# A change to a kernel

A Trainium2 kernel in Tile for eight cores. Each change is traced through the code before it is run; then its result is given, and at the end why.

## The inputs

From the reference program:

~~~python
D_MODEL = 2048
BATCH = 1
SEQ = 256
DEPTH = 4
GRID_W = 64
CTX_LEN = 256
N_MIXERS = 3
D_BRANCH = D_MODEL
NORM_EPS = 1e-6
FOURIER_GROUPS = 8
HEAD_DIM = 64
N_HEADS = D_BRANCH // HEAD_DIM
N_KV_HEADS = 4
GQA_GROUP = N_HEADS // N_KV_HEADS
WINDOW = 128
BLOCK = 128
BAND = 3 * BLOCK
ROPE_BASE = 10000.0
ATTN_SCALE = HEAD_DIM ** -0.5
NEG_INF = -1e30
ATTN_IN = (N_HEADS + 2 * N_KV_HEADS) * HEAD_DIM + D_BRANCH
CONV_WIDTH = 31
N_FOURIER_LAYERS = (DEPTH + 2) // 3
N_ATTN_LAYERS = (DEPTH + 1) // 3
N_CONV_LAYERS = DEPTH // 3
kernel_name = 'hybrid_fourier_window_conformer_dit'
_drawn_inputs = setup_float32
def setup_float32(seed: int = 0) -> dict:
    key = jax.random.key(0)
    ks = jax.random.split(key, 20)
    f32 = jnp.float32
    def nrm(k, shape, s):
        return jax.random.normal(k, shape, f32) * s
    d, e = D_MODEL, D_BRANCH
    return {
        'x': nrm(ks[0], (BATCH, SEQ, d), 1.0),
        'c': nrm(ks[1], (BATCH, d), 1.0),
        'ctx': nrm(ks[2], (BATCH, CTX_LEN, d), 1.0),
        'c_ctx': nrm(ks[3], (d,), 1.0),
        'norm_g': 1.0 + nrm(ks[4], (DEPTH, d), 0.05),
        'ada_w': nrm(ks[5], (DEPTH, d, 3 * d), 0.5 * d ** -0.5),
        'ada_b': nrm(ks[6], (DEPTH, 3 * d), 0.02),
        'four_w_in': nrm(ks[7], (N_FOURIER_LAYERS, d, 2 * e), d ** -0.5),
        'four_w_out': nrm(ks[8], (N_FOURIER_LAYERS, e, d), e ** -0.5),
        'attn_w_in': nrm(ks[9], (N_ATTN_LAYERS, d, ATTN_IN), d ** -0.5),
        'attn_sink': nrm(ks[10], (N_ATTN_LAYERS, N_HEADS), 0.5),
        'attn_w_out': nrm(ks[11], (N_ATTN_LAYERS, e, d), e ** -0.5),
        'conv_w_in': nrm(ks[12], (N_CONV_LAYERS, d, 3 * e), d ** -0.5),
        'conv_dw_w': nrm(ks[13], (N_CONV_LAYERS, CONV_WIDTH, e), CONV_WIDTH ** -0.5),
        'conv_dw_b': nrm(ks[14], (N_CONV_LAYERS, e), 0.02),
        'conv_ln_g': 1.0 + nrm(ks[15], (N_CONV_LAYERS, e), 0.05),
        'conv_ln_b': nrm(ks[16], (N_CONV_LAYERS, e), 0.02),
        'conv_w_out': nrm(ks[17], (N_CONV_LAYERS, e, d), e ** -0.5),
        'final_g': 1.0 + nrm(ks[18], (d,), 0.05),
    }
def setup_float32(seed=0):
    import zlib
    import numpy as np
    out = dict(_drawn_inputs(seed))
    spreads = {}
    factors = {'ctx': 4.026,
     'norm_g': 3.09,
     'ada_b': 2.86,
     'attn_sink': 64.0,
     'conv_dw_b': 8.0,
     'conv_ln_g': 7.604,
     'conv_ln_b': 25.312}
    for name, (base, spread) in spreads.items():
        noise = np.random.default_rng([zlib.crc32(name.encode()), seed]).standard_normal(out[name].shape)
        drawn = base * np.exp(spread * noise) if base else spread * noise
        out[name] = __import__('jax').numpy.asarray(drawn.astype(out[name].dtype))
    for name, factor in factors.items():
        out[name] = (out[name] * factor).astype(out[name].dtype)
    return out
def setup_inputs():
    return {k: jnp.asarray(v).astype(jnp.bfloat16) for k, v in setup_float32(0).items()}
~~~

## The kernel

This version passes the check below. Parts that the changes do not touch are left out, as marked.

~~~python
import numpy as np
import ml_dtypes
import concourse.bass as bass
from concourse import mybir
BF = mybir.dt.bfloat16
F32 = mybir.dt.float32
FR = mybir.dt.float32r
AF = mybir.ActivationFunctionType
ALU = mybir.AluOpType
AX = mybir.AxisListType
G = [list(range(8))]
D = 2048
T = 256
EPS = 1e-6
# ... lines 15 to 63 left out
def kernel(tc, ins, outs):
    nc = tc.nc
    v, act, gp, pe, sp = nc.vector, nc.scalar, nc.gpsimd, nc.tensor, nc.sync
# ... lines 67 to 75 left out
    I32 = mybir.dt.int32
# ... lines 77 to 84 left out
    ):
        def psa(shape=(128, 512), dt=F32):
            return ppa.tile(list(shape), dt, name="psa", tag="psa")
        def psb(shape=(128, 512), dt=F32):
            return ppb.tile(list(shape), dt, name="psb", tag="psb")
        def pso(shape=(128, 512), dt=F32):
            return ppo.tile(list(shape), dt, name="pso", tag="pso")
        def gt(name, shape, dt=BF):
# ... lines 93 to 102 left out
        XG0 = [full(XGx, T), full(XGc, T)]
        XG1 = [full(XGx, 258), full(XGc, 258)]
        XG2 = XG3 = halves(XGx, 130)
        YG0 = [full(YGx, T), full(YGc, T)]
        YG1 = YG2 = YG3 = halves(YGx, 128)
        OG = [YGc[:, h * 2048 : (h + 1) * 2048].rearrange("p (r f) -> p r f", r=8) for h in range(2)]
# ... lines 109 to 114 left out
        SS1 = [stat(f"ss1{s}", 2) for s in range(2)]
        SS2 = [stat(f"ss2{h}", 1) for h in range(2)]
        ST2 = [stat(f"st2{h}", 2) for h in range(2)]
        SS3 = [stat(f"ss3{h}", 1) for h in range(2)]
        SSF = [stat(f"ssf{h}", 1) for h in range(2)]
# ... lines 120 to 124 left out
        ):
            free_sems = list(cc.sems)
            def send(dst, src, pat):
                s = free_sems.pop(0)
                inc = cc.remote_dma_broadcast_einops(dst, src[:], remote_sem=s, repeat=pat)
                cc.wait_inc(s, inc, acquire=[dst])
            PK = "R p k f -> S p (R k) f"
# ... lines 132 to 146 left out
            fg_bf = per.tile([128, T], BF, name="fg_bf")
# ... lines 148 to 152 left out
            warm = per.tile([128, 1], F32, name="warm")
# ... lines 154 to 161 left out
            units = {}
# ... lines 163 to 166 left out
            def hold(unit, piece, inst):
                tc.add_manual_dep(pieces_of[unit][piece], inst.ins.name, SYNC, reason="the exchange goes ahead of this weight piece")
# ... lines 169 to 175 left out
            def load(name, w, base, pieces=4):
                t = wp.tile([128, 16, 256], BF, name=name, tag="w")
                src = w.rearrange("(k p) c -> p k c", p=128)
                n = 16 // pieces
                for i in range(pieces):
                    paced(name, t[:, i * n : (i + 1) * n, :], src[:, i * n : (i + 1) * n, off(base)])
                units[name] = t
# ... lines 183 to 191 left out
            load_ada(0, "sh")
            load("wz0", ins["four_w_in"][0], D)
            paced("cst", cst[:, 0:512].bitcast(F32), cs_d[:, :])
            load("wo0", ins["four_w_out"][0], 0)
            load_ada(0, "gt")
            load_ada(1, "sc")
            load_ada(1, "sh")
            wkv = per.tile([128, 16, 128], BF, name="wkv")
            asrc = ins["attn_w_in"][0].rearrange("(k p) c -> p k c", p=128)
            kvo = (pid // 2) * 64
            for i in range(2):
# ... lines 203 to 211 stand in the diff
            load_ada(2, "sc")
            load_ada(2, "sh")
            lags[0] = 3
            load("wo1", ins["attn_w_out"][0], 0)
            load("wg2", ins["conv_w_in"][0], D)
            load("wa2", ins["conv_w_in"][0], 0)
            load("wz2", ins["conv_w_in"][0], 2 * D)
            load_ada(2, "gt")
            load_ada(3, "sc")
            load_ada(3, "sh")
            load("wo2", ins["conv_w_out"][0], 0)
# ... lines 223 to 227 left out
            load("wo3", ins["four_w_out"][1], 0)
# ... lines 229 to 235 left out
            ones_r = per.tile([128, 128], FR, name="ones_r")
            csil = per.tile([128, 16, 32], BF, name="csil")
            shp = per.tile([128, 16, 32], BF, name="shp")
            gpad = per.tile([128, 2, T + 30], BF, name="gpad")
            v.memset(ones_bf[:], 1.0)
            v.tensor_copy(ones_r[:], ones_bf[:, 0:1].to_broadcast([128, 128]))
            v.memset(csil[:], 0.0)
            v.memset(shp[:], 0.0)
            v.memset(gpad[:], 0.0)
            vc = per.tile([128, 40], F32, name="vc")
            pt = psb((128, 32), BF)
            pe.transpose(pt[:], vec[:], eye[0:32, 0:32])
            cs32 = per.tile([128, 32], F32, name="cs32")
            act.activation(cs32[:], pt[:], AF.Silu)
            for i in range(2):
                hi, src = csil[:, :, i], cs32[:, 16 * i : 16 * i + 16]
                v.tensor_copy(hi, src)
                v.tensor_tensor(out=csil[:, :, 2 + i], in0=src, in1=hi, op=ALU.subtract)
            pt = psb((128, 32), BF)
# ... lines 255 to 257 left out
            AB = vc[:, 8:32].rearrange("p (l j k) -> p l j k", l=4, j=3)
# ... lines 259 to 261 left out
            xT = [per.tile([128, 2, T], F32, name="xTx"), per.tile([128, 2, T], F32, name="xTc")]
# ... lines 263 to 268 left out
            ada = {}
            def row_product(stat_cols, w, ev):
                pr = psb((128, 256))
                for k in range(16):
                    j = k % 4
                    pe.matmul(pr[32 * j : 32 * j + 32, :], stat_cols[:, k, :], w[:, k, :], start=(k < 4), stop=(k >= 12),
                              tile_position=(0, 32 * j))
                rows = sb.tile([128, 256], FR, name="rows", bufs=4)
# ... lines 277 to 281 left out
            def row_cols(rows):
                pc = psb((128, 2, 2))
                for h in range(2):
                    pe.matmul(pc[:, h, :], rows[:, h * 128 : (h + 1) * 128], SEL, start=True, stop=True)
                return pc
            def ada_rows(l, w, ev="v"):
                return row_product(csil, units[f"{w}{l}"], ev)
            def ada_fin(l, w, rows, streams=None):
                if isinstance(rows, tuple):
                    pc, t = rows
                else:
                    pc = row_cols(rows)
                    t = per.tile([128, 2, 2], F32, name=f"ada_{w}{l}")
                j = {"sh": 0, "sc": 1, "gt": 2}[w]
                bias = scb1[:, l, :] if w == "sc" else AB[:, l, j, :]
                if streams is None:
                    streams = (0,) if l > 1 or (l == 1 and w == "gt") else (0, 1)
                for s in streams:
                    v.tensor_tensor(out=t[:, s, :], in0=pc[:, :, s], in1=bias, op=ALU.add)
                    if w == "sc":
                        v.tensor_tensor(out=t[:, s, :], in0=t[:, s, :], in1=NG[:, l, :], op=ALU.mult)
                ada[(w, l)] = t
                return pc, t
            HALF = [slice(0, 128), slice(128, 256)]
            ALL = slice(0, T)
            def stat_cols(dst, sq, h):
                p = psb((128, 2))
# ... lines 309 to 351 stand in the diff
                p = pso((128, n * 128))
                for i, cv in enumerate(colvals):
                    v.tensor_scalar(out=dgt[:, i * 128 : (i + 1) * 128], in0=EYEF, scalar1=cv, scalar2=scale[i], op0=ALU.mult, op1=ALU.mult)
                pe.matmul(p[:], ones_r[:], dgt[:, 0 : n * 128], start=True, stop=True)
# ... lines 356 to 365 stand in the diff
            def bias_of(p, col, half=False):
                bt = sb.tile([128, 1], F32, name="bt", bufs=16)
                v.reduce_sum(out=bt[:], in_=p[:, col : col + 2], axis=AX.X)
                return bt
            def scaled(p, rstd):
                n = rstd.shape[-1]
                t = sb.tile([128, n], F32, name="scl", tag=f"scl{n}", bufs=7 if n == 256 else 4)
                v.tensor_tensor(out=t[:], in0=p[:, 0:n], in1=rstd, op=ALU.mult)
                return t
            def dft1(u, tb, uc, us):
                p = psa()
# ... lines 377 to 387 left out
            def four_y(uc, us, sz, tok, y):
                for b in range(2):
                    p = dft2(uc, us, b, tok)
                    i = v.tensor_tensor(out=y[:, b, :], in0=p[:], in1=sz[:, b, tok], op=ALU.mult)
                return i
# ... lines 393 to 399 left out
            def shift_cols(l, s, xm, n):
                sh = ada[("sh", l)][:, s, :]
                v.tensor_copy(xm[:, :, n], sh)
                v.tensor_tensor(out=xm[:, :, n + 1], in0=sh, in1=xm[:, :, n], op=ALU.subtract)
            def pre_x(l, s):
                a, g = ada[("sc", l + 1)], ada[("gt", l)]
                xa = sb.tile([128, 2, T], F32, name="xa", tag="xa")
                ga = sb.tile([128, 2], F32, name="ga")
# ... lines 408 to 420 left out
            def taps(a, b, eng):
                for i in range(a, b):
                    if eng is v:
                        v.tensor_scalar(out=dg[:, i // 2, i % 2, :], in0=eye, scalar1=dwc[:, i : i + 1], scalar2=None, op0=ALU.mult)
                    else:
                        act.mul(dg[:, i // 2, i % 2, :], eye, dwc[:, i : i + 1])
            def heat(n):
                p = psa()
                for _ in range(n):
                    pe.matmul(p[:, 0:384], eye, cb[:], start=True, stop=True)
            rows = ada_rows(0, "sc")
            pts = [stream_in(0)]
            pct = ada_fin(0, "sc", rows, (0,))
            pts.append(stream_in(1))
            xm = [msg(T), msg(T)]
            def mod0(s):
                for k in range(2):
                    i = v.tensor_scalar(out=xm[s][:, k, :], in0=pts[s][:, k, :], scalar1=ada[("sc", 0)][:, s, k : k + 1], scalar2=None, op0=ALU.mult)
# ... lines 439 to 444 stand in the diff
                sqs.append(sb.tile([128, 2, T], F32, name="sq", tag="xa")[:].bitcast(FR))
# ... lines 446 to 462 stand in the diff
            v.tensor_scalar(out=dwc[:], in0=pt[:], scalar1=0.5, scalar2=None, op0=ALU.mult)
# ... lines 464 to 471 stand in the diff
                sz0.append(act_tile(f"sz0{s}", "sz"))
                uc0.append(act_tile(f"uc0{s}", "uc"))
                us0.append(act_tile(f"us0{s}", "us"))
# ... lines 475 to 481 stand in the diff
            p0(1, 0)
            rows = ada_rows(0, "sh")
            taps(34, 44, v)
            p0(1, 1)
            ada_fin(0, "sh", rows)
            shm = sb.tile([128, 2, 4], BF, name="shm")
            sh = ada[("sh", 0)]
            v.tensor_copy(shm[:, :, 0:2], sh[:].rearrange("p s k -> p k s"))
            v.tensor_tensor(out=shm[:, :, 2:4], in0=sh[:].rearrange("p s k -> p k s"), in1=shm[:, :, 0:2], op=ALU.subtract)
            send(SHG[:], shm, PK)
            taps(44, 52, v)
            def z0(s, b):
                return scaled(proj(units["wz0"], b, XG0[s], T), rs0[:, s, :])
            v.tensor_copy(CS[:, 1, 0::2], CS[:, 0, 0::2])
            v.tensor_scalar(out=CS[:, 1, 1::2], in0=CS[:, 0, 1::2], scalar1=-1.0, scalar2=None, op0=ALU.mult)
            zt = [z0(0, 0)]
            v.tensor_copy(shp[:, :, 0:4], SHG[:])
            b0 = per.tile([128, 2, 2, 2], F32, name="b0")
            zt.append(z0(0, 1))
# ... lines 501 to 528 stand in the diff
            ada_fin(0, "gt", rg)
            ada_fin(1, "sc", r1)
            pre = [pre_x(0, s) for s in range(2)]
            ada_fin(1, "sh", r2)
# ... lines 533 to 538 stand in the diff
                p = proj(wo, b, yg, n)
                return lambda: (
                    v.scalar_tensor_tensor(out=xm[:, b, 0:n], in0=p[:], scalar=ga[:, b : b + 1], in1=xa[:, b, tok], op0=ALU.mult, op1=ALU.add),
                    v.scalar_tensor_tensor(out=xT[s][:, b, tok], in0=p[:], scalar=ada[("gt", l)][:, s, b : b + 1],
                                           in1=xT[s][:, b, tok], op0=ALU.mult, op1=ALU.add),
                )[0]
            wo0 = units["wo0"]
# ... lines 546 to 552 stand in the diff
            for h in range(2):
                i = stat_cols(ssm[:, h : h + 1], sq, h)
# ... lines 555 to 564 stand in the diff
                bt = bias_of(p, T)
                t = scaled(p, rs1[:, s, :])
# ... lines 567 to 579 stand in the diff
            V = per.tile([128, 4, 64], BF, name="V")
            def qproj(b, p):
                bt = bias_of(p, T)
                t = scaled(p, rs1[:, 0, :])
                act.activation(qb[:, b, :], t[:], AF.Identity, bias=bt[:])
                t1 = sb.tile([128, T], F32, name="t1")
                gp.tensor_tensor(out=t1[:], in0=qb[:, b, :], in1=COS, op=ALU.mult)
                return t1
            def qrope(b, t1):
                p = psb((128, T))
                pe.matmul(p[:], ROT, qb[:, b, :], start=True, stop=True)
                t2 = sb.tile([128, T], F32, name="t2")
                v.tensor_tensor(out=t2[:], in0=p[:], in1=SIN, op=ALU.mult)
                v.tensor_tensor(out=qr[:, b, :], in0=t1[:], in1=t2[:], op=ALU.add)
            pq = [proj(units["wq1"], 0, XG1[0], 258)]
            rstd_bc(None, 2, rs1[:, 0, :], w1x)
            kv(0, p)
# ... lines 597 to 606 stand in the diff
            pe.matmul(pk[:, 0:256], RDUP[0:64], t2[:], start=False, stop=True)
            qrope(0, tq0)
            p = proj(wkv, 0, XG1[1], 258)
            rstd_bc(None, 2, rs1[:, 1, :], w1c)
            qrope(1, tq1)
            kv(1, p)
# ... lines 613 to 641 stand in the diff
            es = per.tile([128, 8], F32, name="es")
            den = per.tile([128, 8], F32, name="den")
# ... lines 644 to 648 left out
            def qk(u):
                q, h = u // 4, u % 4
                blk, hf = h // 2, (h % 2) * 64
                p = psa()
                pe.matmul(p[:], qr[hf : hf + 64, blk, HALF[q]], K[hf : hf + 64, :], start=True, stop=False)
                pe.matmul(p[:, (1 - q) * 128 : (2 - q) * 128], eye, MASK[q], start=False, stop=True)
                qps[u] = p
            def mxm(u):
                h = u % 4
                v.reduce_max(out=mx[:, u : u + 1], in_=qps[u][:], axis=AX.X)
                v.scalar_tensor_tensor(out=nm[:, u : u + 1], in0=mx[:, u : u + 1], scalar=-0.125, in1=nsink[:, h : h + 1], op0=ALU.mult, op1=ALU.min)
            def ex(u):
                P = sb.tile([128, 512], BF, name="P", bufs=4)
                act.activation(P[:], qps[u][:], AF.Exp, bias=nm[:, u : u + 1], scale=0.125, accum_out=rsum[:, u : u + 1])
                Ps[u] = P
            def tr(u, eng=None):
                pt = psb((128, 4, 128), BF)
# ... lines 666 to 672 stand in the diff
                PTs[u] = PT
            def pvm(u):
                for c in range(4):
                    pe.matmul(po[:, u, :], PTs[u][:, c, :], V[:, c, :], start=(c == 0), stop=(c == 3))
            def norm(q):
                r = slice(q * 4, q * 4 + 4)
                v.tensor_tensor(out=es[:, r], in0=sinkb[:], in1=nm[:, r], op=ALU.add)
                act.activation(es[:, r], es[:, r], AF.Exp)
                v.tensor_tensor(out=den[:, r], in0=rsum[:, r], in1=es[:, r], op=ALU.add)
                v.reciprocal(rcp[:, r], den[:, r])
            def oscale(q):
                ob = sb.tile([128, 4, 64], BF, name="ob")
                v.tensor_tensor(out=ob[:], in0=po[:, q * 4 : q * 4 + 4, :], in1=rcp[:, q * 4 : q * 4 + 4].unsqueeze(2).to_broadcast([128, 4, 64]), op=ALU.mult)
                return ob
            def ytr(q, ob):
                pt = psb((128, 2, 128), BF)
                for blk in range(2):
                    pe.transpose(pt[:, blk, :], ob[:, 2 * blk : 2 * blk + 2, :].rearrange("p a d -> p (a d)"), eye)
# ... lines 691 to 751 stand in the diff
                i = stat_cols(m[:, 0:1], sq, 0)
# ... lines 753 to 770 stand in the diff
            def gproj(h, late):
                n = 130 if h == 0 else 128
                ths = []
                ps = first_blocks(units["wg2"], XG2, SS2, h, rs2, late)
                for b in range(2):
                    p = ps[b]
                    if h == 0:
                        bg[b] = sb.tile([128, 1], F32, name="hb", bufs=4)
                        v.tensor_scalar(out=bg[b][:], in0=bias_of(p, 128)[:], scalar1=0.5, scalar2=None, op0=ALU.mult)
# ... lines 780 to 783 left out
                for b in range(2):
# ... lines 785 to 788 left out
                    ab = sb.tile([128, 128], F32, name="ab", bufs=2)
                    act.activation(ab[:], t[:], AF.Identity, bias=ba[b][:])
                    v.scalar_tensor_tensor(out=gpad[:, b, 15 + h * 128 : 143 + h * 128], in0=ths[b][:], scalar=1.0,
                                           in1=ab[:], op0=ALU.add, op1=ALU.mult)
            def zproj2(h, b):
                n = 130 if h == 0 else 128
                p = proj(units["wz2"], b, XG2[h], n)
                if h == 0:
                    bz[b] = bias_of(p, 128)
                t = scaled(p, rs2[:, h, :])
# ... lines 799 to 808 stand in the diff
            def ln_send(h):
                m = smsg(2)
                stat_cols(m[:, 0:1], yb, h)
                stat_cols(m[:, 1:2], ysq, h)
                send(ST2[h], m, PM)
# ... lines 814 to 832 stand in the diff
                for b in range(2):
                    v.tensor_tensor(out=e[:, b, :], in0=yb[:, b, HALF[h]].bitcast(F32), in1=p[:, 0:128], op=ALU.mult)
# ... lines 835 to 866 stand in the diff
            uc3 = act_tile("uc3", "uc")
            us3 = act_tile("us3", "us")
            b3 = {}
            def ev3(p, nm, fn, dst, h, b):
# ... lines 871 to 873 left out
                act.activation(dst[:, b, HALF[h]], t[:], fn, bias=b3[nm, b][:])
            def u_in(h, late):
                ps = first_blocks(units["wu3"], XG3, SS3, h, rs3, late)
# ... lines 877 to 887 left out
            rows = ada_rows(3, "gt")
# ... lines 889 to 893 left out
            act.copy(xres[:], xp[:])
            ymF = [msg(128), msg(128)]
            four_y(uc3, us3, sz3, HALF[0], ymF[0])
            send(YG3[0], ymF[0], PK)
            z_in(1, 1)
            four_y(uc3, us3, sz3, HALF[1], ymF[1])
            send(YG3[1], ymF[1], PK)
            pg = psb((128, T))
            pe.matmul(pg[:], SELB, rows[:], start=True, stop=True)
            gbc = per.tile([128, T], F32, name="gbc")
# ... lines 904 to 946 stand in the diff
~~~

## The check

Each version is built for the chip and then run in the instruction-level simulator with its race detector on. The run must end, and the outputs must be finite and agree with the reference within bounds. A version can fail by a data race, a semaphore race, a deadlock, NaN or inf, wrong values, a read of memory that it has not written, or a refusal by the build. The simulator fills memory that was never written with NaN and refuses most reads of bytes that still belong to an earlier tile. Tile gives a tile its slot at its first write; tiles of one tag take their slots in the order in which the code first writes them, while other ready work may be reordered; a deadlock over slots is found when the kernel is built.

## Change 1, to the kernel above

~~~diff
--- before.py
+++ after.py
@@ -203,9 +203,9 @@
                 for j in range(2):
                     kk = slice(j * 8, j * 8 + 8)
                     paced("wkv", wkv[:, kk, i * 64 : i * 64 + 64], asrc[:, kk, bass.ds(kvo + 2048 + 256 * i, 64)])
-            load("wq1", ins["attn_w_in"][0], 0)
             paced("ropet", ropet[:, 0:512].bitcast(F32), rope_d[:, :])
             paced("ropet", rotb[:], rot_d[:, :])
+            load("wq1", ins["attn_w_in"][0], 0)
             load("wz1", ins["attn_w_in"][0], 2560)
             sp.dma_start(out=sink_bf[:], in_=ins["attn_sink"][0][bass.ds(pid * 4, 4)].partition_broadcast(128))
             load_ada(1, "gt")
@@ -309,43 +309,15 @@
                 for k in range(2):
                     pe.matmul(p[:], sq[:, k, h * 128 : (h + 1) * 128], ones_r[:, 0:2], start=(k == 0), stop=(k == 1))
                 return v.tensor_copy(dst, p[:, 0:1])
-            def run(steps):
-                try:
-                    while True:
-                        next(steps)
-                except StopIteration as e:
-                    return e.value
-            def rsqrt_steps(ve, n):
-                y = sb.tile([128, n], F32, name="nw_y", bufs=4)
-                a = sb.tile([128, n], F32, name="nw_a", bufs=4)
-                b = sb.tile([128, n], F32, name="nw_b", bufs=4)
-                v.tensor_scalar(out=y[:].bitcast(I32), in0=ve.bitcast(I32), scalar1=-0.5, scalar2=1597463007.0, op0=ALU.mult, op1=ALU.add)
-                yield
-                for c in (3.0, 12.0):
-                    if n == 1:
-                        v.scalar_tensor_tensor(out=a[:], in0=y[:], scalar=ve, in1=y[:], op0=ALU.mult, op1=ALU.mult)
-                    else:
-                        v.tensor_tensor(out=b[:], in0=y[:], in1=ve, op=ALU.mult)
-                        yield
-                        v.tensor_tensor(out=a[:], in0=b[:], in1=y[:], op=ALU.mult)
-                    yield
-                    y2 = sb.tile([128, n], F32, name="nw_y", bufs=4)
-                    v.scalar_tensor_tensor(out=y2[:], in0=a[:], scalar=c, in1=y[:], op0=ALU.subtract, op1=ALU.mult)
-                    y = y2
-                    yield
+            def rsqrt_d(tot, n):
+                y = sb.tile([128, n], F32, name="rsq", bufs=6)
+                gp.tensor_scalar(out=y[:], in0=tot, scalar1=D * EPS, scalar2=-0.5, op0=ALU.add, op1=ALU.pow)
                 return y
-            def rsqrt(ve, n):
-                return run(rsqrt_steps(ve, n))
-            def rms_steps(ss, n):
+            SQD = D ** 0.5
+            def rms_cols(ss, n):
                 tot = sb.tile([128, n], F32, name="tot", bufs=4)
-                ve = sb.tile([128, n], F32, name="ve", bufs=4)
                 v.tensor_reduce(out=tot[:], in_=ss.rearrange("p r h -> p h r"), axis=AX.X, op=ALU.add)
-                yield
-                v.tensor_scalar(out=ve[:], in0=tot[:], scalar1=1.0 / D, scalar2=EPS, op0=ALU.mult, op1=ALU.add)
-                yield
-                return (yield from rsqrt_steps(ve[:], n))
-            def rms_cols(ss, n):
-                return run(rms_steps(ss, n))
+                return rsqrt_d(tot[:], n)
             def bcast(colvals, scale):
                 n = len(colvals)
                 dgt = sb.tile([128, 512], FR, name="dgt", bufs=2)
@@ -356,10 +328,10 @@
                 return p
             def rstd_bc(ss, n, dst, w=None):
                 w = rms_cols(ss, n) if w is None else w
-                p = bcast([w[:, i : i + 1] for i in range(n)], [1.0 / 16] * n)
+                p = bcast([w[:, i : i + 1] for i in range(n)], [SQD] * n)
                 act.copy(dst, p[:])
-            def proj(wt, b, xg, n):
-                p = psa((128, n))
+            def proj(wt, b, xg, n, pool=psa):
+                p = pool((128, n))
                 for k in range(16):
                     pe.matmul(p[:], wt[:, k, b * 128 : (b + 1) * 128], xg[:, k, 0:n], start=(k == 0), stop=(k == 15))
                 return p
@@ -439,6 +411,9 @@
                 return i
             mod0(0)
             send(XG0[0], xm[0], PK)
+            ada_fin(0, "sc", pct, (1,))
+            mod0(1)
+            send(XG0[1], xm[1], PK)
             heat(4)
             sqs = []
             for s in range(2):
@@ -446,17 +421,19 @@
                 act.activation(sqs[s], pts[s][:], AF.Square)
             for s in range(2):
                 act.copy(xT[s][:], pts[s][:])
-            ada_fin(0, "sc", pct, (1,))
-            hold("sh0", 0, mod0(1))
             ssm = smsg(4)
             for s in range(2):
                 for h in range(2):
-                    stat_cols(ssm[:, 2 * s + h : 2 * s + h + 1], sqs[s], h)
+                    i = stat_cols(ssm[:, 2 * s + h : 2 * s + h + 1], sqs[s], h)
             send(SS0, ssm, PM)
-            send(XG0[1], xm[1], PK)
-            heat(3)
+            hold("sh0", 0, i)
+            heat(6)
             w0 = rms_cols(SS0, 4)
-            pr = [proj(units["wu0"], b, XG0[0], T) for b in range(2)]
+            rs0 = sb.tile([128, 2, T], F32, name="rs0", tag="rs", bufs=1)
+            rs0f = rs0[:].rearrange("p s f -> p (s f)")
+            pr = [proj(units["wu0"], 0, XG0[0], T)]
+            pr.append(proj(units["wu0"], 1, XG0[0], T))
+            rstd_bc(None, 4, rs0f, w0)
             dwc = per.tile([128, 62], F32, name="dwc")
             pt = psb((128, 62), BF)
             pe.transpose(pt[:], vec2[:], eye[0:62, 0:62])
@@ -464,8 +441,6 @@
             pt = psb((128, 6), BF)
             pe.transpose(pt[:], vecb[:], eye[0:6, 0:6])
             v.tensor_copy(vc[:, 32:38], pt[:])
-            rs0 = sb.tile([128, 2, T], F32, name="rs0", tag="rs", bufs=1)
-            rs0f = rs0[:].rearrange("p s f -> p (s f)")
             u0, sz0, uc0, us0 = [], [], [], []
             for s in range(2):
                 u0.append(act_tile(f"u0{s}", "u"))
@@ -475,7 +450,6 @@
             uv = {}
             def p0(s, b):
                 uv[s, b] = scaled(proj(units["wu0"], b, XG0[s], T), rs0[:, s, :])
-            rstd_bc(None, 4, rs0f, w0)
             taps(0, 34, act)
             for b in range(2):
                 uv[0, b] = scaled(pr[b], rs0[:, 0, :])
@@ -501,28 +475,28 @@
             rows = row_product(shp, units["wu0"], "v")
             rz = row_product(shp, units["wz0"], "a")
             zc = [z0(1, 0)]
-            taps(52, 62, v)
             v.tensor_copy(b0[:, 0, :, :], row_cols(rows)[:])
+            v.tensor_copy(b0[:, 1, :, :], row_cols(rz)[:])
             for s in range(2):
                 for b in range(2):
                     act.activation(u0[s][:, b, :], uv[s, b][:], AF.Identity, bias=b0[:, 0, b, s : s + 1])
-            v.tensor_copy(b0[:, 1, :, :], row_cols(rz)[:])
-            for b in range(2):
-                act.activation(sz0[0][:, b, :], zt[b][:], AF.Silu, bias=b0[:, 1, b, 0:1])
-            zc.append(z0(1, 1))
+                if s == 0:
+                    for b in range(2):
+                        act.activation(sz0[0][:, b, :], zt[b][:], AF.Silu, bias=b0[:, 1, b, 0:1])
             dft1(u0[0], 0, uc0[0], us0[0])
             dft1(u0[0], 1, uc0[0], us0[0])
+            zc.append(z0(1, 1))
             ym = [msg(T), msg(T)]
+            four_y(uc0[0], us0[0], sz0[0], ALL, ym[0])
+            send(YG0[0], ym[0], PK)
             dft1(u0[1], 0, uc0[1], us0[1])
             dft1(u0[1], 1, uc0[1], us0[1])
-            four_y(uc0[0], us0[0], sz0[0], ALL, ym[0])
-            send(YG0[0], ym[0], PK)
             for b in range(2):
                 act.activation(sz0[1][:, b, :], zc[b][:], AF.Silu, bias=b0[:, 1, b, 1:2])
             act.activation(warm[:], warm[:], AF.Exp)
             i = four_y(uc0[1], us0[1], sz0[1], ALL, ym[1])
             send(YG0[1], ym[1], PK)
-            hold("wkv", 0, i)
+            hold("wq1", 0, i)
             rg = ada_rows(0, "gt")
             r1 = ada_rows(1, "sc", "a")
             r2 = ada_rows(1, "sh")
@@ -533,6 +507,7 @@
             xm1 = [msg(258), msg(258)]
             for s in range(2):
                 shift_cols(1, s, xm1[s], T)
+            taps(52, 62, v)
             def out_block(l, s, wo, yg, tok, pre, xm, b):
                 xa, ga = pre
                 n = tok.stop - tok.start
@@ -546,7 +521,6 @@
             for b in range(2):
                 i = out_block(0, 0, wo0, YG0[0], ALL, pre[0], xm1[0], b)()
             send(XG1[0], xm1[0], PK)
-            hold("wq1", 0, i)
             sq = squares(0, ALL)
             ssm = smsg(2)
             ev = out_block(0, 1, wo0, YG0[1], ALL, pre[1], xm1[1], 0)
@@ -555,10 +529,9 @@
             send(SS1[0], ssm, PM)
             ev()
             ev = out_block(0, 1, wo0, YG0[1], ALL, pre[1], xm1[1], 1)
-            hold("wq1", 2, ev())
+            ev()
             send(XG1[1], xm1[1], PK)
             sqc = squares(1, ALL)
-            w1x = rms_steps(SS1[0], 2)
             rs1 = sb.tile([128, 2, T], F32, name="rs1", tag="rs", bufs=1)
             kvb = act_tile("kvb", "u")[:].rearrange("p a b -> p (a b)")
             def kv(s, p):
@@ -567,13 +540,11 @@
                 act.activation(kvb[:, s * 256 : (s + 1) * 256], t[:], AF.Identity, bias=bt[:])
             p = proj(wkv, 0, XG1[0], 258)
             ssm = smsg(2)
-            for _ in range(3):
-                next(w1x)
+            w1x = rms_cols(SS1[0], 2)
             for h in range(2):
                 i = stat_cols(ssm[:, h : h + 1], sqc, h)
             send(SS1[1], ssm, PM)
             hold("wz1", 0, i)
-            w1x = run(w1x)
             qb = act_tile("qb", "uc")
             qr = act_tile("qr", "us")
             K = act_tile("K", "u")[:].rearrange("p a b -> p (a b)")
@@ -597,10 +568,10 @@
             v.tensor_copy(ropet[:, 512:896], rotb[:])
             t1 = sb.tile([64, T], FR, name="t1k", bufs=1)
             t2 = sb.tile([64, T], FR, name="t2k", bufs=1)
+            w1c = rms_cols(SS1[1], 2)
             gp.tensor_tensor(out=t1[:], in0=kvb[0:64, 0:256], in1=COS[0:64], op=ALU.mult)
             v.tensor_tensor(out=t2[:], in0=kvb[0:64, 0:256], in1=SIN[0:64], op=ALU.mult)
             tq0 = qproj(0, pq[0])
-            w1c = rms_cols(SS1[1], 2)
             tq1 = qproj(1, proj(units["wq1"], 1, XG1[0], 258))
             pk = psa()
             pe.matmul(pk[:, 0:256], IDUP[0:64], t1[:], start=True, stop=False)
@@ -613,29 +584,29 @@
             act.copy(K[:, 0:256], pk[:, 0:256])
             pv = psb((128, 4, 64))
             sz1 = act_tile("sz1", "sz")
-            def zproj(b):
-                p = proj(units["wz1"], b, XG1[0], 258)
+            def zpost(b, p):
                 bt = bias_of(p, T)
                 hb = sb.tile([128, 1], F32, name="hb", bufs=4)
                 v.tensor_scalar(out=hb[:], in0=bt[:], scalar1=0.5, scalar2=None, op0=ALU.mult)
                 t = scaled(p, rs1[:, 0, :])
                 th = sb.tile([128, T], F32, name="thz", tag="t1")
                 zb = sb.tile([128, T], F32, name="zb", tag="t2")
-                def finish():
+                def acts():
                     act.activation(th[:], t[:], AF.Tanh, bias=hb[:], scale=0.5)
                     act.activation(zb[:], t[:], AF.Identity, bias=bt[:])
+                def finish():
                     v.scalar_tensor_tensor(out=sz1[:, b, :], in0=th[:], scalar=1.0, in1=zb[:], op0=ALU.add, op1=ALU.mult)
-                return finish
+                return acts, finish
             v.tensor_copy(sinkb[:], sink_bf[:])
             v.tensor_scalar(out=nsink[:], in0=sink_bf[:], scalar1=-1.0, scalar2=None, op0=ALU.mult)
-            fz = [zproj(0)]
+            pz0 = proj(units["wz1"], 0, XG1[0], 258)
             pe.matmul(pk[:, 256:512], IDUP[0:64], kvb[0:64, 256:512], start=True, stop=True)
             for c in range(4):
                 pe.matmul(pv[:, c, :], kvb[64:128, c * 128 : (c + 1) * 128], IDUP[64:128, 64:128], start=True, stop=True)
             act.copy(K[:, 256:512], pk[:, 256:512])
+            za0, zf0 = zpost(0, pz0)
+            za0()
             v.tensor_scalar(out=V[:], in0=pv[:], scalar1=0.5, scalar2=None, op0=ALU.mult)
-            fz.append(zproj(1))
-            fz[0]()
             mx = per.tile([128, 8], F32, name="mx")
             nm = per.tile([128, 8], F32, name="nm")
             rsum = per.tile([128, 8], F32, name="rsum")
@@ -666,7 +637,7 @@
                 for c in range(4):
                     pe.transpose(pt[:, c, :], Ps[u][:, c * 128 : (c + 1) * 128], eye)
                 PT = sb.tile([128, 4, 128], BF, name="PT", bufs=3)
-                if u % 2 == 0 or eng is v:
+                if u % 2 == 0 or u == 7:
                     v.tensor_copy(PT[:], pt[:])
                 else:
                     act.copy(PT[:], pt[:])
@@ -691,61 +662,82 @@
                 i = v.tensor_tensor(out=ymA[q][:], in0=pt[:], in1=sz1[:, :, HALF[q]], op=ALU.mult)
                 send(YG1[q], ymA[q], PK)
                 return i
-            qk(0), mxm(0), ex(0)
-            qk(1), mxm(1), ex(1)
-            fz[1]()
-            qk(2), mxm(2), ex(2)
-            qk(3)
-            rg = ada_rows(1, "gt", "a")
-            tr(0)
-            tr(1)
-            mxm(3), ex(3)
-            qk(4), mxm(4), ex(4)
-            pvm(0)
-            tr(2)
-            qk(5), mxm(5)
-            pvm(1)
-            tr(3)
-            ex(5)
-            qk(6), mxm(6), ex(6)
-            r1 = ada_rows(2, "sc", "a")
-            pvm(2)
-            tr(4)
-            norm(0)
-            pvm(3)
-            ob0 = oscale(0)
-            qk(7), mxm(7)
-            tr(5)
-            ex(7)
-            hold("wz2", 0, ytr(0, ob0))
-            pvm(4)
-            tr(6)
-            r2 = ada_rows(2, "sh", "a")
-            pvm(5)
-            tr(7, v)
-            norm(1)
-            pvm(6)
-            pvm(7)
+            def row_mm(l, w):
+                pr = psb((128, 256))
+                for k in range(16):
+                    j = k % 4
+                    pe.matmul(pr[32 * j : 32 * j + 32, :], csil[:, k, :], units[f"{w}{l}"][:, k, :], start=(k < 4), stop=(k >= 12),
+                              tile_position=(0, 32 * j))
+                return pr
+            def row_ev(pr):
+                rows = sb.tile([128, 256], FR, name="rows", bufs=4)
+                act.copy(rows[:], pr[:])
+                return rows
+            qk(0), mxm(0), qk(1)
+            rows = {}
+            for s in range(10):
+                if s + 2 < 8:
+                    qk(s + 2)
+                if s + 1 < 8:
+                    mxm(s + 1)
+                if s < 8:
+                    ex(s)
+                if 1 <= s <= 8:
+                    tr(s - 1)
+                if s >= 2:
+                    pvm(s - 2)
+                if s == 0:
+                    pz1 = proj(units["wz1"], 1, XG1[0], 258, psb)
+                    zf0()
+                elif s == 2:
+                    za1, zf1 = zpost(1, pz1)
+                    pr = row_mm(1, "gt")
+                elif s == 3:
+                    za1()
+                    rows["gt"] = row_ev(pr)
+                elif s == 4:
+                    norm(0)
+                    zf1()
+                    pr = row_mm(2, "sc")
+                elif s == 5:
+                    rows["sc"] = row_ev(pr)
+                    ob0 = oscale(0)
+                elif s == 6:
+                    hold("wz2", 0, ytr(0, ob0))
+                    pr = row_mm(2, "sh")
+                elif s == 7:
+                    rows["sh"] = row_ev(pr)
+                elif s == 8:
+                    norm(1)
             ob1 = oscale(1)
+            act.activation(warm[:], warm[:], AF.Silu)
             ytr(1, ob1)
-            ada_fin(1, "gt", rg)
-            ada_fin(2, "sc", r1)
-            ada_fin(2, "sh", r2)
-            def advance(l, wo, YG, XG, SS):
+            def mods2():
+                ada_fin(1, "gt", rows["gt"])
+                ada_fin(2, "sc", rows["sc"])
+                ada_fin(2, "sh", rows["sh"])
+            def advance(l, wo, YG, XG, SS, mods=None):
                 xms = [msg(130), msg(128)]
+                def evac(b, h, p):
+                    xa, ga = pre
+                    v.scalar_tensor_tensor(out=xms[h][:, b, 0:128], in0=p[:], scalar=ga[:, b : b + 1], in1=xa[:, b, HALF[h]], op0=ALU.mult, op1=ALU.add)
+                    v.scalar_tensor_tensor(out=xT[0][:, b, HALF[h]], in0=p[:], scalar=ada[("gt", l)][:, 0, b : b + 1],
+                                           in1=xT[0][:, b, HALF[h]], op0=ALU.mult, op1=ALU.add)
+                p = proj(wo, 0, YG[0], 128)
+                if mods:
+                    mods()
                 pre = pre_x(l, 0)
                 shift_cols(l + 1, 0, xms[0], 128)
-                for b in range(2):
-                    out_block(l, 0, wo, YG[0], HALF[0], pre, xms[0], b)()
+                evac(0, 0, p)
+                evac(1, 0, proj(wo, 1, YG[0], 128))
                 send(XG[0], xms[0], PK)
                 sqa = squares(0, HALF[0])
-                out_block(l, 0, wo, YG[1], HALF[1], pre, xms[1], 0)()
-                ev = out_block(l, 0, wo, YG[1], HALF[1], pre, xms[1], 1)
+                evac(0, 1, proj(wo, 0, YG[1], 128))
+                p = proj(wo, 1, YG[1], 128)
                 stat_send(SS[0], sqa)
-                ev()
+                evac(1, 1, p)
                 send(XG[1], xms[1], PK)
                 sqb = squares(0, HALF[1])
-                heat(3)
                 return lambda: stat_send(SS[1], sqb)
             def stat_send(dst, sq):
                 m = smsg(1)
@@ -753,18 +745,18 @@
                 send(dst, m, PM)
                 return i
             def first_blocks(w, XG, SS, h, rs, late):
-                unit, other = late if late else (None, None)
+                n = 130 if h == 0 else 128
                 if h == 1:
                     cw = rms_cols(SS[h], 1)
-                ps = [proj(w, 0, XG[h], 130 if h == 0 else 128)]
-                if late:
-                    hold(unit, 0, other())
+                ps = [proj(w, 0, XG[h], n)]
                 if h == 0:
                     cw = rms_cols(SS[h], 1)
-                ps.append(proj(w, 1, XG[h], 130 if h == 0 else 128))
+                    unit, other = late
+                    hold(unit, 0, other())
+                ps.append(proj(w, 1, XG[h], n))
                 rstd_bc(None, 1, rs[:, h, :], cw)
                 return ps
-            late = ("gt2", advance(1, units["wo1"], YG1, XG2, SS2))
+            late = ("gt2", advance(1, units["wo1"], YG1, XG2, SS2, mods2))
             sz2 = act_tile("sz2", "sz")
             rs2 = per.tile([128, 2, 128], F32, name="rs2")
             ba, bg, bz = {}, {}, {}
@@ -799,10 +791,12 @@
                 act.activation(sz2[:, b, HALF[h]], t[:], AF.Silu, bias=bz[b][:])
             yb = act_tile("yb", "uc")
             ysq = act_tile("ysq", "us")
-            def conv(h, bs=(0, 1)):
-                for b in bs:
+            def conv(h, mid=None):
+                for b in range(2):
                     p = psa((128, 128))
                     for k in range(31):
+                        if mid and b == 1 and k == 16:
+                            mid()
                         pe.matmul(p[:], dg[:, k, b, :], gpad[:, b, k + h * 128 : k + h * 128 + 128], start=(k == 0), stop=(k == 30))
                     act.activation(yb[:, b, HALF[h]], p[:], AF.Identity, bias=DWB[:, b : b + 1])
                     act.activation(ysq[:, b, HALF[h]], p[:], AF.Square, bias=DWB[:, b : b + 1])
@@ -814,19 +808,17 @@
             def ln_cols(h):
                 tot = sb.tile([128, 2], F32, name="lt")
                 nmean = sb.tile([128, 1], F32, name="nmean")
-                e1 = sb.tile([128, 1], F32, name="e1")
                 ve = sb.tile([128, 1], F32, name="lve")
                 mw = sb.tile([128, 1], F32, name="mw")
                 v.tensor_reduce(out=tot[:], in_=ST2[h].rearrange("p r h -> p h r"), axis=AX.X, op=ALU.add)
                 v.tensor_scalar(out=nmean[:], in0=tot[:, 0:1], scalar1=-1.0 / D, scalar2=None, op0=ALU.mult)
-                v.tensor_scalar(out=e1[:], in0=tot[:, 1:2], scalar1=D * EPS, scalar2=None, op0=ALU.add)
-                v.scalar_tensor_tensor(out=ve[:], in0=nmean[:], scalar=tot[:, 0:1], in1=e1[:], op0=ALU.mult, op1=ALU.add)
-                w = rsqrt(ve[:], 1)
+                v.scalar_tensor_tensor(out=ve[:], in0=nmean[:], scalar=tot[:, 0:1], in1=tot[:, 1:2], op0=ALU.mult, op1=ALU.add)
+                w = rsqrt_d(ve[:], 1)
                 v.tensor_tensor(out=mw[:], in0=w[:], in1=nmean[:], op=ALU.mult)
                 return [w[:], mw[:]]
             ymC = [msg(128), msg(128)]
-            def ln_apply(h, cv):
-                p = bcast(cv, [D ** 0.5 / 16, D ** 0.5 / 16])
+            def ln_norm(h, cv):
+                p = bcast(cv, [SQD, SQD])
                 e = sb.tile([128, 2, 128], F32, name="lne", bufs=1)
                 f = sb.tile([128, 2, 128], F32, name="lnf", bufs=1)
                 sl = sb.tile([128, 2, 128], F32, name="lns", bufs=1)
@@ -835,32 +827,35 @@
                 for b in range(2):
                     v.tensor_tensor(out=f[:, b, :], in0=e[:, b, :], in1=p[:, 128:256], op=ALU.add)
                     act.activation(sl[:, b, :], f[:, b, :], AF.Silu, scale=LNG[:, b : b + 1], bias=LNB[:, b : b + 1])
+                return sl
+            def ln_out(h, sl):
                 for b in range(2):
                     v.tensor_tensor(out=ymC[h][:, b, :], in0=sl[:, b, :], in1=sz2[:, b, HALF[h]], op=ALU.mult)
+                send(YG2[h], ymC[h], PK)
             gproj(0, late)
             gproj(1, None)
+            zproj2(0, 0)
             conv(0)
-            zproj2(0, 0)
             ln_send(0)
+            cv = ln_cols(0)
+            sl = []
+            conv(1, lambda: sl.append(ln_norm(0, cv)))
             zproj2(0, 1)
-            cv = ln_cols(0)
-            conv(1)
+            ln_send(1)
+            ln_out(0, sl[0])
             zproj2(1, 0)
-            ln_send(1)
-            ln_apply(0, cv)
-            send(YG2[0], ymC[0], PK)
             zproj2(1, 1)
+            cv = ln_cols(1)
             rg = ada_rows(2, "gt", "a")
+            sl = ln_norm(1, cv)
+            ln_out(1, sl)
             r1 = ada_rows(3, "sc", "a")
             r2 = ada_rows(3, "sh", "a")
-            cv = ln_cols(1)
-            ada_fin(2, "gt", rg)
-            ada_fin(3, "sc", r1)
-            ada_fin(3, "sh", r2)
-            heat(4)
-            ln_apply(1, cv)
-            send(YG2[1], ymC[1], PK)
-            late = ("gt3", advance(2, units["wo2"], YG2, XG3, SS3))
+            def mods3():
+                ada_fin(2, "gt", rg)
+                ada_fin(3, "sc", r1)
+                ada_fin(3, "sh", r2)
+            late = ("gt3", advance(2, units["wo2"], YG2, XG3, SS3, mods3))
             rs3 = per.tile([128, 2, 128], F32, name="rs3")
             u3 = act_tile("u3", "u")
             sz3 = act_tile("sz3", "sz")
@@ -904,43 +899,26 @@
             v.tensor_tensor(out=gbc[:], in0=pg[:], in1=gb_bf[:], op=ALU.add)
             x4 = act_tile("x4", "sz")
             got = {}
-            def final_steps(h):
-                w = yield from rms_steps(SSF[h], 1)
-                rst = sb.tile([128, 1], F32, name="rst")
-                v.tensor_scalar(out=rst[:], in0=w[:], scalar1=1.0 / 16, scalar2=None, op0=ALU.mult)
-                yield
-                yield
-                v.tensor_scalar(out=OG[h][:, 0:6, :], in0=OG[h][:, 0:6, :], scalar1=rst[:], scalar2=None, op0=ALU.mult)
-                act.mul(OG[h][:, 6:8, :], OG[h][:, 6:8, :], rst[:])
-                sp.dma_start(out=out[0, h * 128 : (h + 1) * 128, :].rearrange("t (r f) -> t r f", r=8), in_=OG[h])
-                yield
-            def last_steps(h):
+            def last(h):
                 p = psa((128, T))
                 for k in range(16):
                     pe.matmul(p[:], YG3[h][:, k, :], units["wo3"][:, k, :], start=(k == 0), stop=(k == 15))
                 t = sb.tile([128, T], F32, name="fo")
                 v.tensor_tensor(out=t[:], in0=p[:], in1=gbc[:], op=ALU.mult)
-                yield
                 v.tensor_tensor(out=x4[:, h, :], in0=t[:], in1=xres[:, h, :], op=ALU.add)
                 sq = sb.tile([128, T], BF, name="fsq", bufs=1)
                 m = smsg(1)
                 act.activation(sq[:], x4[:, h, :], AF.Square, accum_out=m[:])
                 send(SSF[h], m, PM)
-                yield
                 raw = sb.tile([128, T], BF, name="raw")
-                v.tensor_tensor(out=raw[:], in0=x4[:, h, :], in1=fg_bf[:], op=ALU.mult)
+                v.scalar_tensor_tensor(out=raw[:], in0=x4[:, h, :], scalar=SQD, in1=fg_bf[:], op0=ALU.mult, op1=ALU.mult)
                 send(OG[h], raw, PM)
-                yield
-            run(last_steps(0))
-            a, b = last_steps(1), final_steps(0)
-            next(a)
-            next(b), next(b)
-            next(a)
-            next(b), next(b)
-            next(a)
-            c = final_steps(1)
-            for _ in range(6):
-                next(b)
-            next(c), next(c)
-            run(b)
-            run(c)
+            def store(h, rst):
+                v.tensor_scalar(out=OG[h][:, 0:6, :], in0=OG[h][:, 0:6, :], scalar1=rst[:], scalar2=None, op0=ALU.mult)
+                act.mul(OG[h][:, 6:8, :], OG[h][:, 6:8, :], rst[:])
+                sp.dma_start(out=out[0, h * 128 : (h + 1) * 128, :].rearrange("t (r f) -> t r f", r=8), in_=OG[h])
+            last(0)
+            w = rms_cols(SSF[0], 1)
+            last(1)
+            store(0, w)
+            store(1, rms_cols(SSF[1], 1))
~~~

### Trace

1. The hunks, in order.
   - Loads: `wq1` goes after the two `ropet` pieces.
   - Newton `rsqrt_steps` becomes `rsqrt_d`, one GpSimd add and pow (tag `rsq`, bufs=6); `rms_cols` is plain. Broadcast scales become `SQD`.
   - `proj` takes a pool.
   - Layer 0: `mod0(1)` and `send(XG0[1])` move up, `sh0` is held by `stat_cols`, `rstd_bc` moves up, `b0` and the z block move, `four_y` of stream 0 goes earlier, taps 52..61 move later, and `wq1` is held instead of `wkv`.
   - Layer 1: `w1x` and `w1c` are plain calls, `zproj` splits, and attention becomes a 10-trip loop with `pz1` in psb.
   - `advance` gets `evac` and `mods`; `first_blocks` computes `cw` earlier for h=0.
   - Conv: `mid` runs inside conv(1), `ln_norm` and `ln_out` split, z blocks move.
   - Tail: `last` and `store` are plain.

2. Arithmetic of the new rsqrt. `scalar1=D * EPS, scalar2=-0.5, op0=ALU.add, op1=ALU.pow` gives (tot + D·EPS)^-0.5. Multiplied by `SQD` that is (tot/D + EPS)^-0.5. Old code made 16 times the root, hence its 1/16 factors (Newton factors 3 and 12: each step gives −2 then −8, total 16). Every 1/16 has to go: `rstd_bc` has `[SQD] * n`, `ln_norm` has `[SQD, SQD]`, and the final path puts `scalar=SQD` into `raw` and multiplies by bare `rst`. None is left over.

3. LayerNorm. `ve = nmean*tot0 + tot1` is tot1 − tot0²/D, that is D·var; `e1`'s D·EPS is removed, but `rsqrt_d` adds it. It is added once. `mw = w*nmean`, times SQD, is −mean·rstd. The base is D times a variance, far above zero for the conv outputs with these inputs, so pow sees no negative.

4. Engine legality. `gp.tensor_scalar` reads `tot` in SBUF and writes SBUF; the Trainium skill says GpSimd cannot touch PSUM, and no PSUM operand appears. Are `tot` (VectorE) to pow (GpSimd) to `bcast` (VectorE) ordered? They are accesses to tracked tiles, so Tile puts the semaphores. Tag `rsq` holds n = 4, 2 or 1, at most 16 bytes by 6; three Newton tags go away, so space shrinks.

5. Holds. Does `hold("wq1", 0, i)` close a cycle? `i` is the last `four_y` of stream 1. It needs `wu0`, `sh0`, `wz0`, `cst`, all loaded before `wq1`; it needs nothing from `wkv`, `wq1` or later. `hold("sh0", 0, i)` waits on a stat copy that needs `sqs`, from `stream_in`. `wz1` waits for stats of layer-0 output (`wo0`, earlier). `wz2` waits for `ytr(0)`, which needs `wz1`, `wq1`, `wkv`, all earlier. `gt2` and `gt3` wait for the stat copies ahead of the SS[1] sends, which need `wo1` and `wo2`. No held piece is upstream of its instruction.

6. Layer 0 reads. `b0[:, 0]` and `b0[:, 1]` are both written before the loop that reads them. `scl256` has 7 slots: uv×4, zt×2, zc[0] make 7; `zc[1]` is the eighth and is written after the `u0` activations that free uv tiles. Taps 52..61 are written well before `conv`, from `dwc`, already complete; 0..33, 34..43, 44..51, 52..61 cover all 62.

7. Layer-1 projection. `pk` and `pz0` are both open in psa; `zpost(0, pz0)` reads after the second `pk` copy. `first_blocks` in the passing code also kept two open psa tiles with others waiting, and nothing between `pz0` and its readers asks for a third psa tile. `w1c` waits on VectorE for SS1[1]; `send(SS1[1], ...)` stands before it on every core, so it is met.

8. The loop, by hand. Before: qk0, mxm0, qk1. s=0: qk2, mxm1, ex0, pz1 in psb, zf0. s=1: qk3, mxm2, ex1, tr0. s=2: qk4, mxm3, ex2, tr1, pvm0, zpost(1), row_mm gt. s=5: qk7, mxm6, ex5, tr4, pvm3, oscale(0). s=8: tr7, pvm6, norm(1). s=9: pvm7.
   Does `oscale(0)` see heads 0..3? pvm3 precedes it at s=5 and norm(0) at s=4 follows ex3. `zf1` at s=4 precedes `ytr(0)` at s=6, which reads both blocks of `sz1`.

9. Slots in the loop. qk(s+2) is written before ex(s), so three score tiles are open. If psa had only two slots, ex(s) needs only qk(s) and mxm(s), both earlier, so it can go ahead; no cycle. In psb `pz1` spans tr0 and tr1; the second tr needs only the first's copy. `pr` spans one tr. P has 4 slots against two or three live, PT 3 against two. The psb slot count is left out.

10. `po`: 8×64 fp32 is 2 KiB, one bank. pvm(4) with start clears bits, not data, as the Trainium skill (PSUM) states, and each group of four matmuls closes before the next. `oscale(0)` reading the bank beside pvm(4) is same-tensor, which Tile serialises.

11. Cross-core overwrites. XG1[1] (XGc) may be sent only after YG0[1] from all, which follows `z0(1,1)` by data. XG1[0] needs YG0[0], which follows all XGx reads. XG2[0] lands on XG1[0]'s memory after YG1[0] from all; that depends through `sz1` on `pz1`, the last read of XG1[0]. XG3[0] needs YG2[0], and `ln_out(0)` reads `sz2` of both blocks, so `zproj2(0, 1)` is done. XG3[1] similarly needs `zproj2(1, 1)`. OG lands on YGc, last read at layer 0's out-projection.

12. `mid` in conv(1): at b=1, k=16, the accumulator sits in psa, the broadcast in pso; different banks, so `start=True` clears nothing of the conv sum. ST2[0] is sent by all cores before conv(1), so the PE wait ends. `lns`, bufs=1: `ln_out(0)` reads it before `ln_norm(1)` writes. conv(0) reaches gpad column 30+127 = 157, and gproj(1) stands before it.

13. Closures. `mods2` reads the dict `rows`, rebound only later at `ada_rows(3, "gt")`. `evac` uses `pre`, assigned before the first `evac`. `unit, other = late` runs only for h=0; `gproj(0, late)` supplies it; `u_in`'s calls are left out.

14. Tail. `store` reads `OG[h]` after its send, with `rst` from all SSF; `last(1)` touches the other half. `fsq` has one slot, written and never read again.

15. Weighing: no fault is found. The riskiest new access is the XG2[0] write over XG1[0] with `pz1` now late; `ytr`'s read of `sz1[:, :, HALF[q]]` closes it. What remains open is the builder's view of GpSimd pow and the unseen pool sizes. The forecast is a pass.

Verdict before the run: it passes the check (chance of passing: 87 in 100).

### Result

The version was refused by the build.

~~~text
AssertionError: tensor_scalar on nc.gpsimd: op0=add and op1=pow must each be one of bypass, add, subtract, mult, max, min, is_equal, is_gt, is_ge, is_le, is_lt, the Pool engine's TENSOR_SCALAR op set (neuron-cc: NCC_IXCG966 "Instruction engine check failed (Pool)"; a bit-vector op pair is a Vector-engine-only form there, NCC_IBIR766). not_equal and the bit-vector ops run on nc.vector.tensor_scalar; divide, pow, mod and abs_max on neither engine's tensor_scalar
~~~

## Trying a fix

The message refuses `tensor_scalar` on `nc.gpsimd` with op0=add and op1=pow: add is in the Pool set, pow is not. It also bars pow from the Vector form, so moving the line to `v` would not help. The only printed pow is in the new `rsqrt_d`, which `rms_cols` and `ln_cols` both call. A repair has to supply (tot + D·EPS)^-0.5 without pow in `tensor_scalar`, unscaled, because every caller now multiplies by `SQD`; the old Newton chain returned 16 times the root. Inside `rsqrt_d` one patch serves all callers. The integer seed stays on VectorE, in the form that the passing kernel used. The two Newton steps use multiply and add on GpSimd, y·(1.5 − 0.5·ve·y²), so the work the change moved stays there.

~~~diff
--- before.py
+++ after.py
@@ -312,5 +312,13 @@
             def rsqrt_d(tot, n):
                 y = sb.tile([128, n], F32, name="rsq", bufs=6)
-                gp.tensor_scalar(out=y[:], in0=tot, scalar1=D * EPS, scalar2=-0.5, op0=ALU.add, op1=ALU.pow)
+                ve = sb.tile([128, n], F32, name="rsve", bufs=4)
+                a = sb.tile([128, n], F32, name="rsna", bufs=4)
+                gp.tensor_scalar(out=ve[:], in0=tot, scalar1=1.0, scalar2=D * EPS, op0=ALU.mult, op1=ALU.add)
+                v.tensor_scalar(out=y[:].bitcast(I32), in0=ve[:].bitcast(I32), scalar1=-0.5, scalar2=1597463007.0, op0=ALU.mult, op1=ALU.add)
+                for _ in range(2):
+                    gp.tensor_tensor(out=a[:], in0=y[:], in1=y[:], op=ALU.mult)
+                    gp.tensor_tensor(out=a[:], in0=a[:], in1=ve[:], op=ALU.mult)
+                    gp.tensor_scalar(out=a[:], in0=a[:], scalar1=-0.5, scalar2=1.5, op0=ALU.mult, op1=ALU.add)
+                    gp.tensor_tensor(out=y[:], in0=y[:], in1=a[:], op=ALU.mult)
                 return y
             SQD = D ** 0.5
~~~

Only mult and add remain on GpSimd, both in the printed set, and every operand is in SBUF. Two Newton steps have the old accuracy and leave no factor of 16. The two scratch tags have four slots each, at most 16 bytes of data per slot, and die within the call; four old tags of that size are gone. The main risk is a fault elsewhere in this large change that the build refusal hid, such as a slot cycle. Chance of passing: 82 in 100.

The patched version passed the check.

The run confirms that the build accepts the mult and add forms on GpSimd and that the outputs stay within bounds; no chip ran it. The patch cures the fault for the check. It gives up the single-instruction root: each call now issues ten instructions, nine on GpSimd and the seed on VectorE. No other printed line uses `ALU.pow`, so none needs the same mend.

## Why change 1 failed

Where an operand lies is one condition on a Pool instruction; another is that each of its ops is one the instruction form accepts on that engine. The op set comes from the build's message. Before the change the root came from Newton steps on the Vector engine with `mult`, `add` and `subtract` only, so nothing there met this rule.

On a chip. The build refuses this version, so no program exists and nothing reaches a chip.

The trace in hindsight. Step 4 is the step that failed. It asked about engine legality and checked the memory of the operands: "no PSUM operand appears". It did not check the ops. Step 15 left "the builder's view of GpSimd pow" open and still forecast a pass.

The printed diff gave the cue. `ALU.pow` appears in no other printed line of the kernel or of the diff of change 1, while the other printed `tensor_scalar` calls use `mult` or `add`. With the Pool op set known, that one line decides the case.

Step 2 holds, and the patched version rests on it: it forms y·(1.5 − 0.5·ve·y²) without the factors -2 and -8, so `SQD` stays the right scale. A recount of step 6 bears it out too: tag `scl256` has 7 slots, and uv×4, zt×2 and `zc[0]` fill them. The eighth, `zc[1]`, follows the activations that read the uv tiles and the two `zt` tiles.

To carry over. When a change brings a new ALU op into an instruction, check that op against the set that this instruction form allows on that engine, besides where its operands lie.
